# A change to a kernel

A Trainium2 kernel in Tile for eight cores. Each change is traced through the code before it is run; then its result is given, and at the end why.

## The inputs

From the reference program:

~~~python
D_MODEL = 1024
BATCH = 1
SEQ = 1024
DEPTH = 1
A_WIDTH = D_MODEL // 2
A_HEAD = 64
A_HEADS = A_WIDTH // A_HEAD
A_DECAY_RANK = 64
A_ICLR_RANK = 64
A_GATE_RANK = 128
GN_EPS = 64e-5
B_WIDTH = D_MODEL // 2
B_BLOCKS = 8
B_BLOCK = B_WIDTH // B_BLOCKS
CONV_WIDTH = 4
LRU_C = 8.0
IN_COLS = 3 * A_WIDTH + 2 * B_WIDTH + 2 * D_MODEL
N_GROUPS = 4
EXPERTS_PER_GROUP = 8
N_EXPERTS = N_GROUPS * EXPERTS_PER_GROUP
TOP_K = 2
D_EXPERT = 256
EPS = 1e-6
kernel_name = 'hybrid_rwkv7_rglru_hmoe_adaln'
~~~

The reference program's inputs, by name, type and shape, before any split over the cores:

~~~text
x: bfloat16 [1, 1024, 1024]
c: bfloat16 [1, 1024]
w_ada: bfloat16 [1, 1024, 6144]
b_ada: bfloat16 [1, 6144]
g_mix: bfloat16 [1, 1024]
w_in: bfloat16 [1, 1024, 4608]
mu_rkv: bfloat16 [1, 1536]
mu_wag: bfloat16 [1, 3, 1024]
w0: bfloat16 [1, 512]
w1: bfloat16 [1, 1024, 64]
w2: bfloat16 [1, 64, 512]
a0: bfloat16 [1, 512]
a1: bfloat16 [1, 1024, 64]
a2: bfloat16 [1, 64, 512]
g1: bfloat16 [1, 1024, 128]
g2: bfloat16 [1, 128, 512]
k_k: bfloat16 [1, 512]
k_a: bfloat16 [1, 512]
r_k: bfloat16 [1, 8, 64]
lnx_g: bfloat16 [1, 512]
lnx_b: bfloat16 [1, 512]
conv_w: bfloat16 [1, 4, 1, 512]
conv_b: bfloat16 [1, 512]
w_rgate: bfloat16 [1, 8, 64, 64]
b_rgate: bfloat16 [1, 512]
w_igate: bfloat16 [1, 8, 64, 64]
b_igate: bfloat16 [1, 512]
lam: bfloat16 [1, 512]
p_a: bfloat16 [1, 512, 1024]
p_b: bfloat16 [1, 512, 1024]
w_out: bfloat16 [1, 1024, 1024]
g_ffn: bfloat16 [1, 1024]
w_rg: bfloat16 [1, 1024, 4]
b_rg: bfloat16 [1, 4]
w_re: bfloat16 [1, 1024, 32]
b_re: bfloat16 [1, 32]
w1e: bfloat16 [1, 32, 1024, 256]
w3e: bfloat16 [1, 32, 1024, 256]
w2e: bfloat16 [1, 32, 256, 1024]
g_final: bfloat16 [1024]
w_ada_f: bfloat16 [1024, 2048]
b_ada_f: bfloat16 [2048]
~~~

## The kernel

This version passes the check below. Parts that the changes do not touch are left out, as marked.

~~~python
import math
from concourse import mybir
import concourse.bass as bass
from concourse.libnrt import PhysicalAddress
from concourse.replica_groups import get_dma_mask_from_physical, logical_to_physical_core_id
from concourse.kernels.custom_comms.mesh import tile_mesh_alltoall_device, tile_mesh_allgather_device
A = mybir.AluOpType
F = mybir.ActivationFunctionType
BF = mybir.dt.bfloat16
F32 = mybir.dt.float32
I32 = mybir.dt.int32
U32 = mybir.dt.uint32
ALLC = ("core_a", "core_b", "hbm")
G8 = [list(range(8))]
CW = 0.5 * math.exp(-0.5)
OFFS = {'Aak': 20512,
 'Arb': 166944,
 'Ark': 168992,
 'Bt': 177184,
 'FT': 171040,
 'Gs': 140288,
 'H8': 88576,
 'Kt': 179232,
 'Lh': 32768,
 'M': 129024,
 'N': 148480,
 'No32': 162848,
 'No64': 164896,
 'Nt': 160800,
 'Pa': 195616,
 'Pb': 160800,
 'Pi': 61536,
 'Pm': 150528,
 'Psi': 146432,
 'Q0': 193568,
 'Q1': 197664,
 'Q2': 171040,
 'Qt0': 195616,
 'Qt1': 199712,
 'Qt2': 146432,
 'R': 146432,
 'Ro': 30816,
 'Sc': 28736,
 'St': 81920,
 'T1': 171040,
 'T1t': 173088,
 'T2': 201760,
 'T3': 160800,
 'T4': 173088,
 'T5': 148480,
 'T5t': 197664,
 'T6t': 162848,
 'Tt2': 148480,
 'Tt3': 129024,
 'Tt4': 193568,
 'Vt': 175136,
 'W': 86528,
 'X': 142336,
 'Y': 152608,
 'Y0': 158752,
 'ar': 138240,
 'av': 131072,
 'b16': 81504,
 'b1hl': 127136,
 'b2row': 36864,
 'b32': 142336,
 'bb': 28736,
 'bias': 211104,
 'blk': 208032,
 'bon': 129024,
 'bq': 146432,
 'brf': 210336,
 'brt': 25216,
 'bt0': 62304,
 'bt1': 62816,
 'bt_': 53344,
 'btmp': 28992,
 'bu0': 62560,
 'bu1': 63072,
 'c4': 44032,
 'ca': 37216,
 'cen': 133632,
 'chl': 181280,
 'csum': 38912,
 'cur': 45088,
 'cv': 210752,
 'cwa': 43008,
 'cws': 50240,
 'cwt': 44288,
 'cwv': 44160,
 'cx': 31808,
 'dg': 114688,
 'dl': 20544,
 'eg': 36864,
 'eid': 38912,
 'eidi': 50304,
 'eps': 211072,
 'ev': 16384,
 'fo0': 38912,
 'fo1': 39936,
 'fs': 102400,
 'fsq': 30720,
 'g1row': 126976,
 'g2row': 32768,
 'g2s': 143744,
 'gat': 154656,
 'gb': 152608,
 'gbn': 138240,
 'gbs': 33184,
 'gc': 36960,
 'ge': 36864,
 'gf': 33152,
 'gg': 131072,
 'gl': 156704,
 'gq': 32896,
 'h2b': 40960,
 'h2t': 32768,
 'hb': 203808,
 'heT0': 49152,
 'heT1': 49664,
 'hhl': 134144,
 'hin': 211200,
 'ho': 16416,
 'id2': 209376,
 'idb': 208864,
 'idf': 207520,
 'idx': 50176,
 'io11': 210944,
 'io128': 133120,
 'io20': 210848,
 'j128': 210496,
 'jofs': 211168,
 'k2': 156704,
 'kf': 18464,
 'kkn': 22592,
 'kt_': 18464,
 'la': 26688,
 'lane': 35968,
 'lg': 53344,
 'lm': 44032,
 'lnb': 160800,
 'lnk': 20544,
 'lp': 30784,
 'lt': 40960,
 'lv': 86016,
 'lw': 18464,
 'lwF': 61536,
 'm01': 140288,
 'm018': 210624,
 'm1g': 63328,
 'm1s': 61792,
 'm1t': 36896,
 'm2g': 210144,
 'm2s': 65536,
 'm2t': 4096,
 'm4': 44288,
 'mNb': 142592,
 'mT32': 143104,
 'mT64': 143360,
 'mTR': 80480,
 'mTb': 142848,
 'mg': 81920,
 'mhalf': 81888,
 'mhl': 90112,
 'minc': 81248,
 'mix': 122880,
 'mk': 138240,
 'mlow': 61792,
 'mod1': 127008,
 'mod2': 140288,
 'mt': 133632,
 'mup': 62048,
 'nid': 79968,
 'oh': 32768,
 'onesb': 209632,
 'onesf': 207008,
 'pab': 32768,
 'rbias': 131072,
 'rcv': 0,
 'rkk': 160800,
 'rs0': 127168,
 'rstd': 127200,
 'rt': 44416,
 'rv': 34816,
 's1': 127104,
 's2row': 38912,
 'sc_': 32768,
 'sdat': 35712,
 'sfrow': 36864,
 'sge': 32896,
 'sh01': 131072,
 'sh10': 83968,
 'shrow': 34816,
 'slot': 33024,
 'sq2': 98304,
 'sqd': 134144,
 'sqk': 22592,
 'sqs': 122912,
 'ss': 127072,
 'ssum': 35712,
 'sv': 2048,
 't8': 44480,
 'ta': 24640,
 'tg': 114688,
 'th0': 47104,
 'th1': 48128,
 'th_c': 37184,
 'thr': 211136,
 'ti': 129024,
 'tile_f': 36000,
 'tl': 27712,
 'tmq0': 24640,
 'tmq1': 20544,
 'tmq2': 22560,
 'toh': 35520,
 'tr': 0,
 'ustr': 209888,
 'v1a': 61536,
 'v1b': 209120,
 'v1t': 208544,
 'v1u': 88064,
 'v2': 81760,
 'v2d': 28736,
 'vals': 35904,
 'vc': 36896,
 'vct': 37152,
 'vid': 211008,
 'w13': 0,
 'w2a': 65536,
 'w2s': 143616,
 'wa1': 32800,
 'wa2': 32800,
 'wgc0': 81920,
 'wgc1': 90112,
 'wgc2': 98304,
 'wgc3': 106496,
 'whi': 74848,
 'win': 69728,
 'wl': 118816,
 'wlo': 129024,
 'wout': 49152,
 'wrf': 205856,
 'wrg': 80992,
 'wrs': 138240,
 'wrt': 24640,
 'x1T': 32768,
 'x1t': 94208,
 'xT': 0,
 'x_sb': 16416,
 'xc': 24640,
 'xc2': 26688,
 'xch': 16416,
 'xg0': 181280,
 'xg1': 183328,
 'xg2': 185376,
 'xg3': 187424,
 'xg4': 189472,
 'xgT0': 38912,
 'xgT1': 40960,
 'xm0': 24640,
 'xm1': 114688,
 'xm2': 118784,
 'xo': 28736,
 'xown': 191520,
 'ya': 88064,
 'yb': 162848,
 'yc': 81920,
 'yrv': 122880,
 'ysd': 142336,
 'ysq': 164896,
 'yt0': 43008,
 'yt1': 45056,
 'zer': 158752}
def input_shard_spec():
    c1 = (None, ALLC)
    return {
        "w0": c1, "a0": c1, "k_k": c1, "k_a": c1, "r_k": (None, ALLC, None), "lnx_g": c1, "lnx_b": c1,
        "conv_w": (None, None, None, ALLC), "conv_b": c1, "b_rgate": c1, "b_igate": c1, "lam": c1,
        "w2": (None, None, ALLC), "a2": (None, None, ALLC), "g2": (None, None, ALLC),
        "w_rgate": (None, ALLC, None, None), "w_igate": (None, ALLC, None, None),
    }
def kernel(tc, ins, outs):
    nc = tc.nc
    V, S, PE, PL, SY = nc.vector, nc.scalar, nc.tensor, nc.gpsimd, nc.sync
    pid = nc.partition_id()
    ins = {k: v[:] for k, v in ins.items()}
    outs = [o[:] for o in outs]
    with tc.sbuf_pool(name="sb", bufs=1) as sb, tc.psum_pool(name="ps", bufs=8) as pp:
        def T(name, shape, dt=F32):
            return sb.tile(shape, dt, name=name, tag=name, offset=OFFS[name])
        ps_n = [0]
        def PS(dt=F32):
            ps_n[0] += 1
            return pp.tile([128, 512 if dt == F32 else 1024], dt, name="ps%d" % ps_n[0], tag="ps")
        H = [slice(0, 64), slice(64, 128)]
        mm = PE.matmul
        with tc.manual_schedule():
            row = lambda ap: ap.flatten().rearrange("(r c) -> r c", c=128)
            off = {}
            def vec_tile(name, src, eng):
                o = 0
                t = T(name, [sum(k for _, k in src), 128], BF)
                for n, k in src:
                    off[n] = (name, o)
                    eng.dma_start(out=t[o:o + k, :], in_=row(ins[n]))
                    o += k
                return t
            vc = vec_tile("vc", [("c", 8)], SY)
            wa1 = T("wa1", [128, 8, 256], BF)
            wada = ins["w_ada"][0].rearrange("(k p) c -> p k c", p=128)
            S.dma_start(out=wa1[:], in_=wada[:, :, bass.ds(pid * 256, 256)])
            x_sb = T("x_sb", [128, 8, 1024], BF)
            def xload(i):
                SY.dma_start(out=x_sb[:, 2 * i:2 * i + 2, :], in_=ins["x"][0, i * 256:(i + 1) * 256, :].rearrange("(a p) d -> p a d", p=128))
            xload(0)
            v1a = vec_tile("v1a", [("g_mix", 8), ("b_ada", 48), ("mu_wag", 24)], SY)
            xload(1)
            m1s = T("m1s", [128, 2])
            wv = ins["w_in"][0].rearrange("(k p) c -> p k c", p=128)
            win = T("win", [128, 8, 5, 64], BF)
            wl = T("wl", [128, 8, 256], BF)
            def late_loads():
                gate = nc.dram_tensor("gate_m1", [128, 2], F32)
                SY.dma_start(out=gate[:], in_=m1s[:])
                for q in (0, 1):
                    SY.dma_start(out=win[:, :, q, :], in_=wv[:, :, bass.ds(pid * 64 + 512 * q, 64)])
                xload(2)
                xload(3)
                for n, lo, hi in (("w1", 0, 64), ("a1", 64, 128), ("g1", 128, 256)):
                    SY.dma_start(out=wl[:, :, lo:hi], in_=ins[n][0].rearrange("(k p) c -> p k c", p=128))
                for q in (3, 2, 4):
                    SY.dma_start(out=win[:, :, q, :], in_=wv[:, :, bass.ds(pid * 64 + 512 * q, 64)])
# ... lines 333 to 346 left out
            V.memset(xT[:, :, 0:1], 0.0)
            cur = T("cur", [128, 4, 516])
            V.memset(cur[0:64, :, 0:4], 0.0)
            idb = T("idb", [128, 128], BF)
            V.tensor_copy(idb[:], idf[:])
# ... lines 352 to 358 left out
            VCA = lambda n, lo, hi: (v1t if off[n][0] == "v1a" else v1u)[:, off[n][1] + lo:off[n][1] + hi]
            VC = lambda n, j=0: VCA(n, 8 * j, 8 * j + 8)
# ... lines 361 to 366 left out
            V.tensor_copy(chl[:, :, 0], ca[:])
            V.tensor_tensor(chl[:, :, 1], ca[:], chl[:, :, 0], A.subtract)
            def xtrans(i):
                pt = PS(BF)
                for k in range(8):
                    PE.transpose(pt[:, k * 128:(k + 1) * 128], x_sb[:, i, k * 128:(k + 1) * 128], idb[:])
                V.tensor_copy(xT[:, :, 1 + i * 128:1 + (i + 1) * 128], pt[:].rearrange("p (k c) -> p k c", k=8))
# ... lines 374 to 376 left out
            def xsq(i, eng):
                if eng is S:
                    S.activation(sqs[:], x_sb[:, i, :], F.Square, accum_out=ss[:, i:i + 1])
                else:
                    V.scalar_tensor_tensor(sqd[:], x_sb[:, i, :], 1.0, x_sb[:, i, :], A.mult, A.mult, accum_out=ss[:, i:i + 1])
# ... lines 382 to 402 left out
            for i, n in enumerate(v2n):
                c2[n] = i
                SY.dma_start(out=v2[i:i + 1, :], in_=ins[n].flatten().rearrange("(r c) -> r c", c=64))
            c2["conv"] = 11
            SY.dma_start(out=v2[11:15, :], in_=ins["conv_w"][0, :, 0, :])
            c2["mu"] = 15
# ... lines 409 to 468 left out
            V.scalar_tensor_tensor(mT32[:], mup[:], -1.0, b32f, A.mult, A.mult)
            V.scalar_tensor_tensor(mT64[:], mup[:], -1.0, mT32[:], A.mult, A.subtract)
            V.tensor_tensor(mT32[:], mT32[:], mTb[:], A.subtract)
            V.tensor_scalar(mTR[:, 0, :], mup[:], -1.0, None, A.mult)
            V.tensor_copy(mTR[:, 1, :], minc[:])
# ... lines 474 to 479 left out
            V.tensor_copy(b1hl[:, :, 0], b1)
            V.tensor_tensor(b1hl[:, :, 1], b1, b1hl[:, :, 0], A.subtract)
            whi = T("whi", [128, 8, 320], BF)
            wlo = T("wlo", [128, 8, 320], BF)
            def wscale(k, lo, hi):
                wk = win[:, k, lo:hi, :].rearrange("p q c -> p (q c)")
                S.activation(whi[:, k, lo * 64:hi * 64], wk, F.Copy, scale=s1[:, k:k + 1])
                V.scalar_tensor_tensor(wlo[:, k, lo * 64:hi * 64], wk, s1[:, k:k + 1], whi[:, k, lo * 64:hi * 64], A.mult, A.subtract)
            for k in range(4):
                wscale(k, 0, 2)
            for i in range(4, 8):
                xtrans(i)
                wscale(i, 0, 2)
            gb = T("gb", [128, 512])
            def project_units(q):
                pq = PS()
                n = 0
                for k in range(8):
                    for w in (whi, wlo):
                        for h in range(2):
                            mm(pq[H[h], :], w[:, k, q * 64:(q + 1) * 64], xT[:, k, 1 + h * 512:1 + (h + 1) * 512], start=n == 0, stop=n == 15)
                        n += 1
                    yield pq
            def adv(g, n):
                for _ in range(n):
                    p = next(g)
                return p
            def project(q):
                return adv(project_units(q), 8)
            def ev_mul(q, pq):
                V.tensor_tensor(cur[:, q, 4:516], pq[:], R[:], A.mult)
            def ev_bias(q):
                S.activation(cur[:, q, 4:516], cur[:, q, 4:516], F.Identity, bias=bias[:, q:q + 1])
            def ev_halo(q):
                V.tensor_copy(cur[64:128, q, 0:4], cur[0:64, q, 512:516])
            def evict(q, pq):
                ev_mul(q, pq)
                ev_bias(q)
                ev_halo(q)
# ... lines 519 to 545 left out
            R = T("R", [128, 512])
# ... lines 547 to 559 left out
            for kk in K2:
                V.tensor_tensor(ho[:, kk, 0], ho[:, kk, 0], mk[:, bass.ds(pid * 128, 1)].to_broadcast([128, 4]), A.mult)
                V.tensor_tensor(dl[:, kk, :], ho[:, kk, 0:128], ho[:, kk, 1:129], A.subtract)
            for j, kr in ((0, range(0, 4)), (0, range(4, 8)), (2, range(4, 8))):
                for k in kr:
# ... lines 565 to 577 left out
            def lora(kk):
                for j in (1, 0):
                    for k in range(kk.start, kk.stop):
                        mm(pL[H[j], 0:128], lwF[:, k, H[j]], xm[j][:, k, :], start=k == 0, stop=k == 7)
                for k in range(kk.start, kk.stop):
                    mm(pG_[:, 0:128], lwF[:, k, 128:256], xm[2][:, k, :], start=k == 0, stop=k == 7)
# ... lines 584 to 588 left out
            V.tensor_copy(bt[:], pb[:, 0:10])
            bias = T("bias", [128, 5])
            bv = bt[:].rearrange("p (a b) -> p a b", b=2)
            V.tensor_tensor(bias[:], bv[:, :, 0], bv[:, :, 1], A.add)
            pv2 = PS(BF)
            PE.transpose(pv2[:, 0:18], v2d[:], idb[0:18, 0:18])
            lora(K2[1])
            ev_mul(1, pq1)
            ev_bias(1)
            cv = T("cv", [128, 18])
            V.tensor_copy(cv[:], pv2[:, 0:18])
            CV = lambda n, j=0: cv[:, c2[n] + j:c2[n] + j + 1]
            cx = T("cx", [128, 16])
            V.tensor_scalar(cx[:, 0:3], cv[:, c2["mu"]:c2["mu"] + 3], -1.0, 1.0, A.mult, A.add)
            ev_mul(0, pq0)
            ev_bias(0)
            mix = T("mix", [128, 3, 512])
            rr_, kk_, vv_ = mix[:, 0, :], mix[:, 1, :], mix[:, 2, :]
            tmqs = {}
            def mix_a(q):
                tmqs[q] = T("tmq%d" % q, [128, 512])
                S.activation(tmqs[q][:], cur[:, q, 4:516], F.Copy, scale=cx[:, q:q + 1])
            def mix_b(q):
                V.scalar_tensor_tensor(mix[:, q, :], cur[:, q, 3:515], CV("mu", q), tmqs[q][:], A.mult, A.add)
            def mixq(q):
                mix_a(q)
                mix_b(q)
            la = T("la", [128, 2, 128])
            lp = T("lp", [128, 2, 2, 128], BF)
            S.activation(la[0:64, 0, :], pL[0:64, 0:128], F.Tanh)
            V.tensor_copy(la[64:128, 0, :], pL[64:128, 0:128])
            V.tensor_copy(lp[:, 0, 0], la[:, 0])
            V.tensor_tensor(lp[:, 1, 0], la[:, 0], lp[:, 0, 0], A.subtract)
            ev_halo(1)
            mix_a(1)
            S.activation(la[:, 1, :], pG_[:, 0:128], F.Tanh, scale=0.5)
            V.tensor_scalar(la[:, 1, :], la[:, 1, :], 0.5, 0.5, A.mult, A.add)
            V.tensor_copy(lp[:, 0, 1], la[:, 1])
            V.tensor_tensor(lp[:, 1, 1], la[:, 1], lp[:, 0, 1], A.subtract)
            lcc.remote_dma_broadcast_einops(lg[:], lp[:].rearrange("p a b c -> p (a b c)"), remote_sem=lcc.sems[0], repeat="R P F -> S P R F")
            lcc.wait_inc(lcc.sems[0], 16, acquire=[lg[:]])
            lctx.__exit__(None, None, None)
            lgv = lg[:].rearrange("p r (a b c) -> p r a b c", a=2, b=2)
            S.preload_act_table_set("natural_log_exp_and_others")
            mix_b(1)
            pq3u = project_units(3)
            adv(pq3u, 3)
            sqk = T("sqk", [128, 512])
            S.activation(sqk[:], kk_, F.Square, scale=CV("k_k"))
            pkk = PS()
            mm(pkk[:], blk[:], sqk[:], start=True, stop=True)
            pq3 = adv(pq3u, 5)
            V.tensor_scalar(cx[:, 3:5], cv[:, c2["w0"]:c2["w0"] + 2], 0.5, None, A.mult)
            V.tensor_scalar(cx[:, 5:6], CV("k_a"), 0.5, None, A.mult)
            V.tensor_scalar(cx[:, 6:7], CV("k_a"), -0.5, 1.0, A.mult, A.add)
            V.tensor_scalar(cx[:, 7:9], cv[:, c2["b_rgate"]:c2["b_rgate"] + 2], 0.5, None, A.mult)
            tl = T("tl", [128, 4])
            V.tensor_scalar(tl[:, 3:4], CV("lam"), -1.0, 0.0, A.mult, A.max)
            ev_halo(0)
            mix_a(0)
            S.activation(tl[:, 0:1], CV("lam"), F.Abs)
            S.activation(tl[:, 1:2], tl[:, 0:1], F.Exp, scale=-1.0)
            S.activation(tl[:, 2:3], tl[:, 1:2], F.Ln, bias=1.0)
            mix_b(0)
            lnk = T("lnk", [128, 512])
            S.activation(lnk[:], pkk[:], F.Ln, bias=eps[:, 0:1])
            S.activation(lnk[:], lnk[:], F.Exp, scale=-0.5)
            S.preload_act_table_set("exp_and_others")
            V.tensor_tensor(cx[:, 9:10], tl[:, 2:3], tl[:, 3:4], A.add)
            V.tensor_scalar(cx[:, 9:10], cx[:, 9:10], 4.0, None, A.mult)
            hhl = T("hhl", [128, 2, 8, 128], BF)
            V.tensor_copy(hhl[:, 0], ho[:, :, 1:129])
            V.tensor_tensor(hhl[:, 1], ho[:, :, 1:129], hhl[:, 0], A.subtract)
            kkn = T("kkn", [128, 512])
            V.scalar_tensor_tensor(kkn[:], kk_, CV("k_k"), lnk[:], A.mult, A.mult)
            pq2u = project_units(2)
            adv(pq2u, 4)
            evict(3, pq3)
            xc = T("xc", [128, 512])
            xc2 = T("xc2", [128, 512])
            V.tensor_scalar(xc[:], cur[:, 3, 4:516], CV("conv", 3), CV("conv_b"), A.mult, A.add)
            V.scalar_tensor_tensor(xc2[:], cur[:, 3, 3:515], CV("conv", 2), xc[:], A.mult, A.add)
            V.scalar_tensor_tensor(xc[:], cur[:, 3, 2:514], CV("conv", 1), xc2[:], A.mult, A.add)
            V.scalar_tensor_tensor(xc2[:], cur[:, 3, 1:513], CV("conv", 0), xc[:], A.mult, A.add)
            xch = T("xch", [128, 2, 512], BF)
            S.copy(xch[:, 0, :], xc2[:])
            tg = T("tg", [128, 16, 128])
            def gate_units():
                for b in range(4):
                    pgt = PS()
                    for j in range(4):
                        n = 0
                        for k in range(8):
                            for l in range(2):
                                mm(pgt[:, j * 128:(j + 1) * 128], wgc[b][:, k, j * 128:(j + 1) * 128], hhl[:, l, k, :], start=n == 0, stop=n == 15)
                                n += 1
                                if n % 4 == 0:
                                    gdone[b] = (pgt, b * 16 + j * 4 + n // 4)
                                    yield
            gdone = {}
            gu = gate_units()
            def fill(n):
                for _ in range(n):
                    next(gu, None)
            def gate_tanh(b):
                S.activation(tg[:, b * 4:b * 4 + 4, :].rearrange("p a t -> p (a t)"), gdone[b][0][:], F.Tanh, scale=0.5)
            pz, pa, pgg = PS(), PS(), PS()
            for h in range(2):
                for l in range(2):
                    rr = slice(h * 4, h * 4 + 4)
                    mm(pz[H[h], :], w2s[0:64, :], lgv[0:64, rr, l, 0, :], start=l == 0, stop=l == 1)
            for h in range(2):
                for l in range(2):
                    rr = slice(h * 4, h * 4 + 4)
                    mm(pa[H[h], :], w2s[64:128, :], lgv[64:128, rr, l, 0, :], start=l == 0, stop=l == 1)
                    mm(pgg[H[h], :], g2s[:], lgv[:, rr, l, 1, :], start=l == 0, stop=l == 1)
            pq2 = adv(pq2u, 4)
            pq4u = project_units(4)
            lw = T("lw", [128, 8, 64])
            fl = lambda t: t[:].rearrange("p c t -> p (c t)")
            S.activation(fl(lw), pz[:], F.Tanh, scale=0.5, bias=cx[:, 3:4])
            ta = T("ta", [128, 512])
            S.activation(ta[:], pa[:], F.Tanh, scale=0.5, bias=cx[:, 4:5])
            V.tensor_scalar(lw[:], lw[:], 1.0, None, A.add)
            Sc = T("Sc", [128, 8, 64])
            V.tensor_tensor_scan(fl(Sc), m01[:].rearrange("p c t -> p (c t)"), fl(lw), 0.0, A.mult, A.add)
            Pm = T("Pm", [128, 8, 65])
            V.memset(Pm[:, :, 0:1], 1.0)
            Pi = T("Pi", [128, 8, 64])
            S.activation(Pi[:], Sc[:], F.Exp, scale=CW)
            S.activation(Pm[:, :, 1:65], Sc[:], F.Exp, scale=-CW)
            gat = T("gat", [128, 512])
            S.copy(gat[:], pgg[:])
            c8 = lambda ap: ap.rearrange("p (c t) -> p c t", c=8)
            kf = T("kf", [128, 512])
            PL.tensor_scalar(kf[:], ta[:], cx[:, 5:6], cx[:, 6:7], A.mult, A.add)
            k2 = T("k2", [128, 512])
            PL.tensor_tensor(k2[:], kk_, kf[:], A.mult)
            bb = T("bb", [128, 512])
            V.scalar_tensor_tensor(bb[:], ta[:], 1.0, kkn[:], A.add, A.mult)
            bt_ = T("bt_", [128, 8, 64])
            V.scalar_tensor_tensor(bt_[:], c8(bb[:]), 0.5, Pi[:], A.mult, A.mult)
            ar = T("ar", [128, 8, 2, 64])
            V.tensor_tensor(ar[:, :, 0, :], c8(kkn[:]), Pm[:, :, 0:64], A.mult)
            V.tensor_tensor(ar[:, :, 1, :], c8(rr_), Pm[:, :, 1:65], A.mult)
            kt_ = T("kt_", [128, 8, 64])
            V.tensor_tensor(kt_[:], c8(k2[:]), Pi[:], A.mult)
            V.tensor_tensor(xch[:, 1, :], xc2[:], xch[:, 0, :], A.subtract)
            wrt = T("wrt", [128, 8, 36], BF)
            SY.dma_start(out=wrt[:, :, 0:4], in_=ins["w_rg"][0].rearrange("(k p) c -> p k c", p=128))
            SY.dma_start(out=wrt[:, :, 4:36], in_=ins["w_re"][0].rearrange("(k p) c -> p k c", p=128))
            brt = T("brt", [1, 36], BF)
            SY.dma_start(out=brt[:, 0:4], in_=ins["b_rg"])
            SY.dma_start(out=brt[:, 4:36], in_=ins["b_re"])
            hall = nc.dram_tensor("hall", [1024, 1024], BF)
            ybuf = nc.dram_tensor("ybuf", [1024, 1024], BF)
            zer = T("zer", [128, 1024], BF)
            def prod(width, lhs, rhs):
                nb = (8 * width) // 512
                ts = [PS() for _ in range(nb)]
                per = 512 // width
                for c in range(8):
                    for h in range(2):
                        mm(ts[c // per][H[h], (c % per) * width:(c % per + 1) * width], lhs(c, h), rhs(c, h), start=True, stop=True)
                return ts
            bt_l = lambda c, h: bt_[H[h], c, :]
            kt_l = lambda c, h: kt_[H[h], c, :]
            ar_l = lambda c, h: ar[H[h], c, :, :].rearrange("p a t -> p (a t)")
            a_l = lambda c, h: ar[H[h], c, 0, :]
            idh = lambda c, h: idf[H[h], H[h]]
            nidh = lambda c, h: nid[H[h], H[h]]
            m8 = lambda m: m[:].unsqueeze(1).to_broadcast([128, 8, 64])
            p8 = lambda p: p[:].rearrange("p (c t) -> p c t", c=8)
            sq = lambda t: (lambda c, h: t[H[h], c, :])
            pN = prod(64, a_l, bt_l)[0]
            N = T("N", [128, 8, 64])
            V.tensor_tensor(N[:], p8(pN), m8(mNb), A.mult)
            pTR = prod(128, bt_l, ar_l)
            Nt = T("Nt", [128, 8, 64])
            No32 = T("No32", [128, 8, 64])
            No64 = T("No64", [128, 8, 64])
            Arb = T("Arb", [128, 8, 64])
            Aak = T("Aak", [128, 8, 64])
            Ark = T("Ark", [128, 8, 64])
            m4 = lambda m: m[:].unsqueeze(1).to_broadcast([128, 4, 64])
            for b in range(2):
                p4 = pTR[b][:].rearrange("p (c a t) -> p c a t", c=4, a=2)
                V.tensor_tensor(Nt[:, b * 4:b * 4 + 4, :], p4[:, :, 0, :], m4(mTb), A.mult)
                V.tensor_tensor(No32[:, b * 4:b * 4 + 4, :], p4[:, :, 0, :], m4(mT32), A.mult)
                V.tensor_tensor(No64[:, b * 4:b * 4 + 4, :], p4[:, :, 0, :], m4(mT64), A.mult)
                V.tensor_tensor(Arb[:, b * 4:b * 4 + 4, :], p4[:, :, 1, :], m4(minc), A.mult)
            T1 = T("T1", [128, 8, 64])
            T1t = T("T1t", [128, 8, 64])
            V.tensor_tensor(T1[:], N[:], m8(id2), A.add)
            V.tensor_tensor(T1t[:], Nt[:], m8(id2), A.add)
            pKR = prod(128, kt_l, ar_l)
            mneg = mTR[:, 0, :]
            for b in range(2):
                p4 = pKR[b][:].rearrange("p (c a t) -> p c a t", c=4, a=2)
                V.tensor_tensor(Aak[:, b * 4:b * 4 + 4, :], p4[:, :, 0, :], mneg.unsqueeze(1).to_broadcast([128, 4, 64]), A.mult)
                V.tensor_tensor(Ark[:, b * 4:b * 4 + 4, :], p4[:, :, 1, :], m4(minc), A.mult)
            Vt = T("Vt", [128, 8, 64])
            Bt = T("Bt", [128, 8, 64])
            Kt = T("Kt", [128, 8, 64])
            X = T("X", [128, 8, 128])
            v8 = vv_.rearrange("p (c t) -> p c t", c=8)
            S.copy(Bt[:], p8(prod(64, bt_l, idh)[0]))
            S.copy(Kt[:], p8(prod(64, kt_l, idh)[0]))
            S.copy(X[:, :, 0:64], p8(prod(64, a_l, nidh)[0]))
            evict(2, pq2)
            mixq(2)
            pq4 = adv(pq4u, 8)
            V.tensor_tensor(gb[:], pq4[:], R[:], A.mult)
            fill(4)
            S.copy(Vt[:], p8(prod(64, lambda c, h: v8[H[h], c, :], idh)[0]))
            pg = [PS(), PS()]
            for j in range(2):
                for h in range(2):
                    for l in range(2):
                        mm(pg[j][H[h], :], wrg[H[h], j, :], xch[H[h], l, :], start=l == 0, stop=l == 1)
            pm2 = PS()
            for i in range(6):
                for k in range(8):
                    mm(pm2[:, 2 * i:2 * i + 2], wa2[:, k, i * 128:(i + 1) * 128], chl[:, k, :], start=k == 0, stop=k == 7)
            S.copy(X[:, :, 64:128], p8(prod(64, sq(Aak), sq(Vt))[0]))
            wrf = T("wrf", [128, 8, 36])
            PL.tensor_copy(wrf[:], wrt[:])
            brf = T("brf", [1, 36])
            PL.tensor_copy(brf[:], brt[:])
            PL.memset(zer[:], 0.0)
            SY.dma_start(out=ybuf[:].rearrange("(r p) d -> p r d", p=128), in_=zer[:].unsqueeze(1).to_broadcast([128, 8, 1024]))
            onesb = T("onesb", [128, 128], BF)
            PL.memset(onesb[:], 1.0)
            ustr = T("ustr", [128, 128], BF)
            PL.affine_select(ustr[:], onesb[:], [[1, 128]], A.is_gt, 0.0, base=0, channel_multiplier=-1)
            PL.tensor_tensor(ustr[:], ustr[:], onesb[:], A.subtract)
            thr = T("thr", [128, 7])
            PL.iota(thr[:], [[128, 7]], base=128, channel_multiplier=0, allow_small_or_imprecise_dtypes=True)
            io11 = T("io11", [128, 11])
            PL.iota(io11[:], [[128, 11]], base=1, channel_multiplier=0, allow_small_or_imprecise_dtypes=True)
            io128 = T("io128", [128, 128])
            PL.iota(io128[:], [[1, 128]], base=0, channel_multiplier=0, allow_small_or_imprecise_dtypes=True)
            io20 = T("io20", [128, 20])
            PL.iota(io20[:], [[1, 20]], base=0, channel_multiplier=0, allow_small_or_imprecise_dtypes=True)
            vid = T("vid", [128, 8, 2])
            PL.iota(vid[:, :, 0], [[0, 8]], base=0, channel_multiplier=1, allow_small_or_imprecise_dtypes=True)
            PL.iota(vid[:, :, 1], [[128, 8]], base=-4096, channel_multiplier=0, allow_small_or_imprecise_dtypes=True)
            j128 = T("j128", [128, 4, 8])
            PL.iota(j128[:], [[128, 4], [0, 8]], base=1, channel_multiplier=0, allow_small_or_imprecise_dtypes=True)
            jofs = T("jofs", [128, 4])
            PL.iota(jofs[:], [[128, 4]], base=-384, channel_multiplier=0, allow_small_or_imprecise_dtypes=True)
            m018 = T("m018", [128, 4, 8])
            PL.memset(m018[:], 1.0)
            PL.memset(m018[:, :, 0:1], 0.0)
            NX = 5
            xgs = [T("xg%d" % i, [128, 1024], BF) for i in range(NX)]
            for t in xgs:
                PL.memset(t[:], 0.0)
            cen = T("cen", [128, 128])
            V.scalar_tensor_tensor(cen[:], blk[:], -1.0 / 64, idf[:], A.mult, A.add)
            tr = T("tr", [128, 512])
            ti = T("ti", [128, 512])
            S.activation(tr[:], pg[0][:], F.Tanh, scale=0.5, bias=cx[:, 7:8])
            S.activation(ti[:], pg[1][:], F.Tanh, scale=0.5, bias=cx[:, 8:9])
            sv = T("sv", [128, 512])
            V.tensor_scalar(sv[:], tr[:], cx[:, 9:10], cx[:, 9:10], A.mult, A.add)
            V.scalar_tensor_tensor(ti[:], ti[:], 1.0, xc2[:], A.add, A.mult)
            tsv = tr
            S.activation(tsv[:], sv[:], F.Tanh)
            av = T("av", [128, 512])
            S.activation(av[:], sv[:], F.Exp, scale=-1.0)
            bq = T("bq", [128, 512])
            V.tensor_tensor(bq[:], av[:], av[:], A.mult)
            V.scalar_tensor_tensor(bq[:], bq[:], 1.0, tsv[:], A.add, A.mult)
            m2t = T("m2t", [128, 12])
            V.tensor_copy(m2t[:], pm2[:, 0:12])
            m2v = m2t[:].rearrange("p (a b) -> p a b", b=2)
            m2s = T("m2s", [128, 6])
            V.tensor_tensor(m2s[:], m2v[:, :, 0], m2v[:, :, 1], A.add)
            m2g = T("m2g", [128, 8, 6])
            tile_mesh_allgather_device(tc, m2g[:], m2s[:], "R P F -> S P R F", replica_groups=G8)
            fill(4)
            pab = T("pab", [128, 8, 1024], BF)
            SY.dma_start(out=pab[0:64, :, :], in_=ins["p_a"][0].rearrange("(r c) d -> c r d", c=64))
            SY.dma_start(out=pab[64:128, :, :], in_=ins["p_b"][0].rearrange("(r c) d -> c r d", c=64))
            wout = T("wout", [128, 8, 1024], BF)
            SY.dma_start(out=wout[:], in_=ins["w_out"][0].rearrange("(k p) c -> p k c", p=128))
            w13 = T("w13", [128, 4, 8, 512], BF)
            w2a = T("w2a", [128, 4, 2, 1024], BF)
            for j in range(4):
                SY.dma_start(out=w13[:, j, :, 0:256], in_=ins["w1e"][0][bass.ds(pid + 8 * j, 1)].rearrange("o (k p) f -> p (o k) f", p=128))
                SY.dma_start(out=w13[:, j, :, 256:512], in_=ins["w3e"][0][bass.ds(pid + 8 * j, 1)].rearrange("o (k p) f -> p (o k) f", p=128))
                SY.dma_start(out=w2a[:, j], in_=ins["w2e"][0][bass.ds(pid + 8 * j, 1)].rearrange("o (k p) f -> p (o k) f", p=128))
            xown = T("xown", [128, 1024], BF)
            SY.dma_start(out=xown[:], in_=ins["x"][0, bass.ds(pid * 128, 128), :])
            def tt(name):
                return T(name, [128, 8, 64])
            Q, Qt, Tc, Tt = N, Nt, T1, T1t
            for j in range(4):
                if j < 3:
                    Q2, Q2t = tt("Q%d" % j), tt("Qt%d" % j)
                    S.copy(Q2[:], p8(prod(64, sq(Qt), sq(Q))[0]))
                    S.copy(Q2t[:], p8(prod(64, sq(Q), sq(Qt))[0]))
                if j:
                    Tn, Ttn = tt("T%d" % (j + 1)), tt("Tt%d" % (j + 1))
                    V.tensor_tensor(Tn[:], p8(prod(64, sq(Qt), sq(Tc))[0]), Tc[:], A.add)
                    V.tensor_tensor(Ttn[:], p8(prod(64, sq(Q), sq(Tt))[0]), Tt[:], A.add)
                    Tc, Tt = Tn, Ttn
                if j == 1:
                    lnb = T("lnb", [128, 512])
                    S.preload_act_table_set("natural_log_exp_and_others")
                    S.activation(lnb[:], bq[:], F.Ln, bias=eps[:, 1:2])
                    S.activation(lnb[:], lnb[:], F.Exp, scale=0.5)
                    V.scalar_tensor_tensor(ti[:], ti[:], 0.5, lnb[:], A.mult, A.mult)
                    hb = T("hb", [128, 512])
                    V.tensor_tensor_scan(hb[0:64, :], av[0:64, :], ti[0:64, :], 0.0, A.mult, A.add)
                    hin = T("hin", [128, 1])
                    V.tensor_copy(hin[64:128, :], hb[0:64, 511:512])
                    V.tensor_tensor_scan(hb[64:128, :], av[64:128, :], ti[64:128, :], hin[64:128, :], A.mult, A.add)
                Q, Qt = Q2, Q2t
            Pa = tt("Pa")
            S.copy(Pa[:], p8(prod(64, sq(No32), sq(Tc))[0]))
            T5, T5t = tt("T5"), tt("T5t")
            fill(2)
            V.tensor_tensor(T5[:], p8(prod(64, sq(Tt), sq(Pa))[0]), Tc[:], A.add)
            V.tensor_tensor(T5t[:], p8(prod(64, sq(Pa), sq(Tt))[0]), Tt[:], A.add)
            Pb = tt("Pb")
            S.copy(Pb[:], p8(prod(64, sq(No64), sq(T5))[0]))
            fill(2)
            T6t = tt("T6t")
            V.tensor_tensor(T6t[:], p8(prod(64, sq(Pb), sq(T5t))[0]), T5t[:], A.add)
            def bcast(name, j0, dt):
                t = T(name, [128, 1024], dt)
                for b in range(2):
                    px = PS()
                    for j in range(4):
                        sel = idb[0:48, j0 + b * 4 + j:j0 + b * 4 + j + 1].to_broadcast([48, 128])
                        mm(px[:, j * 128:(j + 1) * 128], sel, mt[:, 0, :], start=True, stop=dt == BF)
                        if dt == F32:
                            mm(px[:, j * 128:(j + 1) * 128], sel, mt[:, 1, :], start=False, stop=True)
                    S.copy(t[:, b * 512:(b + 1) * 512], px[:])
                return t
            M = T("M", [128, 8, 128])
            fill(2)
            pM = prod(128, sq(T6t), sq(X))
            for b in range(2):
                (S.copy if b else V.tensor_copy)(M[:, b * 4:b * 4 + 4, :], pM[b][:].rearrange("p (c t) -> p c t", c=4))
            fill(2)
            m1_l = lambda c, h: M[H[h], c, 0:64]
            m2_l = lambda c, h: M[H[h], c, 64:128]
            FT = tt("FT")
            V.tensor_tensor(FT[:], p8(prod(64, m1_l, sq(Bt))[0]), m8(id2), A.add)
            def prod2(l1, r1, l2, r2):
                p = PS()
                for c in range(8):
                    for h in range(2):
                        o = p[H[h], c * 64:(c + 1) * 64]
                        mm(o, l1(c, h), r1(c, h), start=True, stop=False)
                        mm(o, l2(c, h), r2(c, h), start=False, stop=True)
                return p
            Psi = T("Psi", [128, 8, 128])
            PL.memset(Psi[:], 0.0)
            V.tensor_tensor(Psi[:, :, 64:128], p8(prod2(sq(Bt), m2_l, sq(Kt), sq(Vt))), Pm[:, :, 64:65].to_broadcast([128, 8, 64]), A.mult)
            rkk = T("rkk", [128, 512])
            V.scalar_tensor_tensor(rkk[:], rr_, CV("r_k"), k2[:], A.mult, A.mult)
            W = tt("W")
            V.tensor_tensor(W[:], p8(prod(64, m1_l, sq(Arb))[0]), ar[:, :, 1, :], A.add)
            Y0 = T("Y0", [128, 512])
            S.copy(Y0[:], prod2(m2_l, sq(Arb), sq(Vt), sq(Ark))[:])
            ysd = T("ysd", [128, 8, 2, 128], BF)
            def ysplit(src, dp, h, lo_eng):
                d = ysd[H[dp], h * 4:h * 4 + 4, :, :]
                s4 = src[H[h], :].rearrange("p (r t) -> p r t", r=4)
                S.copy(d[:, :, 0, :], s4)
                if h == dp:
                    V.tensor_tensor(d[:, :, 1, :], s4, d[:, :, 0, :], A.subtract)
                else:
                    f = T("sh%d%d" % (dp, h), [128, 512])
                    S.copy(f[H[dp], :], src[H[h], :])
                    V.tensor_tensor(d[:, :, 1, :], f[H[dp], :].rearrange("p (r t) -> p r t", r=4), d[:, :, 0, :], A.subtract)
            gl = T("gl", [128, 512])
            S.activation(gl[:], gb[:], F.Gelu_apprx_tanh, bias=bias[:, 4:5])
            gate_tanh(0)
            S.preload_act_table_set("natural_log_exp_and_others")
            St = T("St", [128, 9, 128])
            V.memset(St[:, 0, :], 0.0)
            V.tensor_copy(St[:, 0, 0:64], id2[:])
            pG = PS()
            pY = PS()
            bon = T("bon", [128, 512])
            gg = T("gg", [128, 512])
# ... lines 980 to 982 left out
            for c in range(8):
# ... lines 984 to 997 left out
                if c == 4:
                    V.tensor_scalar(gg[:], gat[:], CV("lnx_g"), None, A.mult)
                if c == 5:
                    V.scalar_tensor_tensor(gbn[:], bon[:], CV("lnx_b"), gat[:], A.add, A.mult)
                if c == 6:
                    V.tensor_copy(Gs[64:128, 0:448], pG[64:128, 0:448])
# ... lines 1004 to 1008 left out
            Y = T("Y", [128, 512])
# ... lines 1010 to 1032 left out
            V.tensor_copy(mt[:, 0, :], pmt[0:48, 0:128])
            V.tensor_tensor(mt[:, 1, :], pmt[0:48, 0:128], mt[:, 0, :], A.subtract)
            ysplit(yb, 1, 0, None)
            ysplit(yb, 1, 1, None)
# ... lines 1037 to 1066 left out
            for b in range(2):
# ... lines 1068 to 1080 left out
                V.tensor_tensor(mg[:, sl, :], mg[:, sl, :], mgb[:, sl, :], A.add)
                S.copy(mhl[:, 0, sl, :], mg[:, sl, :])
                V.tensor_tensor(mhl[:, 1, sl, :], mg[:, sl, :], mhl[:, 0, sl, :], A.subtract)
            x1t = T("x1t", [128, 1024])
            for b in range(2):
# ... lines 1086 to 1120 left out
            V.max(t8[:], lm[:])
            V.tensor_tensor(rt[:, 4:5], t8[:, 1:2], t8[:, 0:1], A.subtract)
            S.activation(rt[:, 5:6], rt[:, 4:5], F.Exp)
            b2row = bcast("b2row", 8, BF)
# ... lines 1125 to 1153 left out
            V.tensor_copy(vals[:, :, 2], csum[:])
            V.tensor_tensor(vals[:, :, 3], csum[:], vals[:, :, 2], A.subtract)
            sc_ = T("sc_", [128, 4, 8])
            V.tensor_tensor_scan(sc_[:].rearrange("p j r -> p (j r)"), m018[:].rearrange("p j r -> p (j r)"), pc[:, 32:64], 0.0, A.mult, A.add)
# ... lines 1158 to 1165 left out
            V.tensor_tensor_scan(gc[:, 1:5], onesf[:, 0:4], gf[:], 0.0, A.mult, A.add)
            gb = T("gbs", [128, 4])
            V.scalar_tensor_tensor(gb[:], gc[:, 0:4], 128.0, jofs[:], A.mult, A.subtract)
            sge = T("sge", [128, 4, 8])
            V.scalar_tensor_tensor(sge[:], slot[:], 128.0, gb[:].unsqueeze(2).to_broadcast([128, 4, 8]), A.is_ge, A.mult)
            V.tensor_tensor(slot[:], slot[:], j128[:], A.add)
            V.tensor_tensor(slot[:], slot[:], sge[:], A.add)
# ... lines 1173 to 1178 left out
            tile_f = T("tile_f", [128, 8])
            V.tensor_tensor(tile_f[:], ssum[:], lane[:], A.subtract)
            toh = T("toh", [128, 8, 11], BF)
            V.tensor_tensor(toh[:], tile_f[:].unsqueeze(2).to_broadcast([128, 8, 11]), io11[:].unsqueeze(1).to_broadcast([128, 8, 11]), A.is_equal)
# ... lines 1183 to 1207 left out
            def egather(i):
                PL.indirect_dma_start(xgs[i % NX][:], None, hall[:], bass.IndirectOffsetOnAxis(ap=idx[:, i:i + 1], axis=0), bounds_check=1023, oob_is_err=False)
            ew = {}
            scat = []
            def estage_t(i):
                sfx = "%d" % (i % 2)
                xg = xgs[i % NX]
                pt = PS(BF)
                for k in range(8):
                    PE.transpose(pt[:, k * 128:(k + 1) * 128], xg[:, k * 128:(k + 1) * 128], idb[:])
                xgT = T("xgT" + sfx, [128, 1024], BF)
                V.tensor_copy(xgT[:, 0:512], pt[:, 0:512])
                S.copy(xgT[:, 512:1024], pt[:, 512:1024])
                e = slice(i, i + 1) if i < 4 else bass.ds(PE.value_load(eidi[0:1, i - 4:i - 3], min_val=0, max_val=3), 1)
                ew[i] = (xgT, e)
# ... lines 1223 to 1261 left out
            def overflow(lo, hi):
                for i in range(lo, hi):
                    egather(i)
                estage_t(lo)
                for i in range(lo, hi):
                    if i + 1 < hi:
                        estage_t(i + 1)
                    estage_h(i)
                    estage_y(i)
# ... lines 1271 to 1297 left out
            def route(arm):
                r = arm.logical % 8
                ph = lambda q: logical_to_physical_core_id(arm.logical - r + q, arm.node_id_4)
                return r, ph
# ... lines 1302 to 1319 left out
~~~

## The check

Each version is built for the chip and then run in the instruction-level simulator with its race detector on. The run must end, and the outputs must be finite and agree with the reference within bounds. A version can fail by a data race, a semaphore race, a deadlock, NaN or inf, wrong values, a read of memory that it has not written, or a refusal by the build. The simulator fills memory that was never written with NaN and refuses most reads of bytes that still belong to an earlier tile. Tile gives a tile its slot at its first write; tiles of one tag take their slots in the order in which the code first writes them, while other ready work may be reordered; a deadlock over slots is found when the kernel is built.

## Change 1, to the kernel above

~~~diff
--- before.py
+++ after.py
@@ -668,10 +668,7 @@
             xc2 = T("xc2", [128, 512])
             V.tensor_scalar(xc[:], cur[:, 3, 4:516], CV("conv", 3), CV("conv_b"), A.mult, A.add)
             V.scalar_tensor_tensor(xc2[:], cur[:, 3, 3:515], CV("conv", 2), xc[:], A.mult, A.add)
-            V.scalar_tensor_tensor(xc[:], cur[:, 3, 2:514], CV("conv", 1), xc2[:], A.mult, A.add)
-            V.scalar_tensor_tensor(xc2[:], cur[:, 3, 1:513], CV("conv", 0), xc[:], A.mult, A.add)
             xch = T("xch", [128, 2, 512], BF)
-            S.copy(xch[:, 0, :], xc2[:])
             tg = T("tg", [128, 16, 128])
             def gate_units():
                 for b in range(4):
@@ -712,6 +709,8 @@
             V.tensor_scalar(lw[:], lw[:], 1.0, None, A.add)
             Sc = T("Sc", [128, 8, 64])
             V.tensor_tensor_scan(fl(Sc), m01[:].rearrange("p c t -> p (c t)"), fl(lw), 0.0, A.mult, A.add)
+            bb = T("bb", [128, 512])
+            V.scalar_tensor_tensor(bb[:], ta[:], 1.0, kkn[:], A.add, A.mult)
             Pm = T("Pm", [128, 8, 65])
             V.memset(Pm[:, :, 0:1], 1.0)
             Pi = T("Pi", [128, 8, 64])
@@ -724,8 +723,6 @@
             PL.tensor_scalar(kf[:], ta[:], cx[:, 5:6], cx[:, 6:7], A.mult, A.add)
             k2 = T("k2", [128, 512])
             PL.tensor_tensor(k2[:], kk_, kf[:], A.mult)
-            bb = T("bb", [128, 512])
-            V.scalar_tensor_tensor(bb[:], ta[:], 1.0, kkn[:], A.add, A.mult)
             bt_ = T("bt_", [128, 8, 64])
             V.scalar_tensor_tensor(bt_[:], c8(bb[:]), 0.5, Pi[:], A.mult, A.mult)
             ar = T("ar", [128, 8, 2, 64])
@@ -733,7 +730,8 @@
             V.tensor_tensor(ar[:, :, 1, :], c8(rr_), Pm[:, :, 1:65], A.mult)
             kt_ = T("kt_", [128, 8, 64])
             V.tensor_tensor(kt_[:], c8(k2[:]), Pi[:], A.mult)
-            V.tensor_tensor(xch[:, 1, :], xc2[:], xch[:, 0, :], A.subtract)
+            V.scalar_tensor_tensor(xc[:], cur[:, 3, 2:514], CV("conv", 1), xc2[:], A.mult, A.add)
+            V.scalar_tensor_tensor(xc2[:], cur[:, 3, 1:513], CV("conv", 0), xc[:], A.mult, A.add)
             wrt = T("wrt", [128, 8, 36], BF)
             SY.dma_start(out=wrt[:, :, 0:4], in_=ins["w_rg"][0].rearrange("(k p) c -> p k c", p=128))
             SY.dma_start(out=wrt[:, :, 4:36], in_=ins["w_re"][0].rearrange("(k p) c -> p k c", p=128))
@@ -781,6 +779,8 @@
             T1t = T("T1t", [128, 8, 64])
             V.tensor_tensor(T1[:], N[:], m8(id2), A.add)
             V.tensor_tensor(T1t[:], Nt[:], m8(id2), A.add)
+            S.copy(xch[:, 0, :], xc2[:])
+            V.tensor_tensor(xch[:, 1, :], xc2[:], xch[:, 0, :], A.subtract)
             pKR = prod(128, kt_l, ar_l)
             mneg = mTR[:, 0, :]
             for b in range(2):
@@ -797,8 +797,6 @@
             S.copy(X[:, :, 0:64], p8(prod(64, a_l, nidh)[0]))
             evict(2, pq2)
             mixq(2)
-            pq4 = adv(pq4u, 8)
-            V.tensor_tensor(gb[:], pq4[:], R[:], A.mult)
             fill(4)
             S.copy(Vt[:], p8(prod(64, lambda c, h: v8[H[h], c, :], idh)[0]))
             pg = [PS(), PS()]
@@ -894,6 +892,10 @@
                     V.tensor_tensor(Tn[:], p8(prod(64, sq(Qt), sq(Tc))[0]), Tc[:], A.add)
                     V.tensor_tensor(Ttn[:], p8(prod(64, sq(Q), sq(Tt))[0]), Tt[:], A.add)
                     Tc, Tt = Tn, Ttn
+                if j < 2:
+                    pq4 = adv(pq4u, 4)
+                if j == 2:
+                    V.tensor_tensor(gb[:], pq4[:], R[:], A.mult)
                 if j == 1:
                     lnb = T("lnb", [128, 512])
                     S.preload_act_table_set("natural_log_exp_and_others")
~~~

### Trace

1. Hunks in order.
 - The last two conv taps (`xc`, `xc2`) and `S.copy(xch[:, 0, :], xc2[:])` leave their early place.
 - `bb` moves up to just after the scan that writes `Sc`.
 - Its old lines go.
 - The two conv taps reappear after `kt_`, and the `xch[:, 1]` subtract leaves.
 - The `xch` copy and subtract reappear after `T1t`.
 - `pq4 = adv(pq4u, 8)` and the `gb` multiply leave their place before `fill(4)`.
 - They reappear in the j loop: 4 units at j=0, 4 at j=1, `gb` at j=2.
 - `OFFS` is not altered. Buffers: `xc`, `xc2`, `xch`, `bb`, `Sc`, `ta`, `R`, `gb`, `xT`, `whi`, `wlo`, PSUM tag "ps".

2. Operand legality. Every moved instruction keeps its operands, shapes and engine. The `gb` multiply has one PSUM input, `pq4[:]`, so the Trainium skill's limit of one PSUM tensor input per VectorE instruction is kept. `bb` still comes after the tanh that writes `ta` and after `kkn`. H does not arise from operands.

3. Does the late conv still own its bytes? `xc` is [128,512] F32, 2048 bytes at 24640, so 24640..26688. `ta` has the same 24640 and size. `S.activation(ta[:], pa[:], ...)` is its first write and still stands early. Formerly the last access of `xc` was the fourth tap, before that write. Now the fourth tap, `V.scalar_tensor_tensor(xc2[:], cur[:, 3, 1:513], CV("conv", 0), xc[:], ...)`, comes after `kt_`, far behind the first write of `ta`.

4. Consequence of step 3. `ta` can have its bytes only when all accessors of `xc` are done, the moved V taps included. On V, a strict FIFO, `bb` stands ahead of those taps and reads `ta`. So the tanh on S waits for the taps, the taps stand behind `bb`, and `bb` waits for the tanh. That is a cycle on every schedule, because `tc.manual_schedule()` keeps the written order. If the write of `ta` were let through instead, the tap would use bytes that had passed to another tile.

5. `bb` against `Sc`. Both lie at 28736 with 2048 bytes (`[128, 8, 64]` F32 = `[128, 512]` F32). The scan writes `Sc`, then `bb` takes the bytes, and only afterwards do `S.activation(Pi[:], Sc[:], ...)` and the `Pm` exponential read `Sc`. `bb` must wait for the `Pm` exponential. `V.memset(Pm[:, :, 0:1], 1.0)`, which V holds behind `bb`, writes only column 0 of `Pm`, and the exponential writes the other columns. So the overlap only makes `bb` wait for the two exponentials.

6. `xc2` and `xch` after the move. `xc2` covers 26688..28736; the visible tiles there (`la`, `tl`) end earlier, and `wrt` covers only 24640..25216. `xch` at 16416..18464 ends where `kf` and `kt_` begin. The copy and subtract still precede `mm(pg[j][H[h], :], wrg..., xch...)`. Nothing wrong here beyond `xc`.

7. Deferred projection inputs. `project_units(4)` reads `xT` at 0 (8 × 1025 × 2 = 16400 bytes), `whi` at 74848..79968 and `wlo` at 129024..134144. Before the j loop the code writes `tr` at 0, `sv` at 2048 and `w13` at 0..32768 over `xT`, `w2a` from 65536 over `whi`, and `ti` at 129024 and `av` at 131072 over `wlo`. The matmuls at j=0 and j=1 therefore read tiles whose bytes have been claimed.

8. `R` for `gb`. `R` occupies 146432..148480. `bq` has the same offset and is written before the loop, while `V.tensor_tensor(gb[:], pq4[:], R[:], A.mult)` now follows at j=2. Both instructions are on V, so `bq` would have to wait for an instruction behind it on its own queue. Another cycle.

9. Is the PSUM tag overfilled? After `pq4` opens at j=0 there are four products at j=1 and four at j=2 before `gb` reads it: eight further tiles. In the passing code the gate tile opened by `fill(4)` stays open across many more than eight "ps" tiles, until `gate_tanh(0)`, while freed banks circulate. With slots drawn from a free pool, `pq4` and the gate tile hold two banks and the short-lived products share six. Bank use leads to no failure.

10. Weighing. The lifetimes in steps 3, 7 and 8 no longer fit the fixed offsets. The first met is `ta` waiting for `xc`, whose later accesses wait for `ta`. Slots are given at first write and slot cycles are found at the build, so a deadlock ranks first. The competing form is a refused access to bytes held by another tile, G, if an overlapping write were admitted. The forecast is failure by deadlock.

Verdict before the run: it deadlocks (chance of passing: 3 in 100).

### Result

The version deadlocked.

~~~text
concourse.bass_interp.DeadlockException: Deadlock detected!
Tile ta_825 (needed by I-826, InstActivation from kernel.py::708) is waiting for a slot of tag 'ta' (without tag= or offset=, a tile's tag is its name) of pool 'sb' (bufs=1); live tiles on the bytes of that tag's free slots: xc_786.
If tiles on the same bytes must be live at the same time, give one of them other bytes, for example with offset= or a larger ring window.
Core 0, ins I-831, InstTensorScalarPtr from kernel.py::713 deadlocked waiting for instruction I-826, InstActivation from kernel.py::708 to complete in instruction I-831
Core 0, ins I-833, InstMemset from kernel.py::715 deadlocked waiting for instruction I-831, InstTensorScalarPtr from kernel.py::713 to start in instruction I-833
Core 0, ins I-835, InstActivation from kernel.py::717 deadlocked waiting for instruction I-826, InstActivation from kernel.py::708 to start in instruction I-835
Core 0, ins I-836, InstActivation from kernel.py::718 deadlocked waiting for instruction I-835, InstActivation from kernel.py::717 to start in instruction I-836
Core 0, ins I-838, InstTensorCopy from kernel.py::720 deadlocked waiting for instruction I-836, InstActivation from kernel.py::718 to start in instruction I-838
Core 0, ins I-840, InstTensorScalarPtr from kernel.py::723 deadlocked waiting for instruction I-826, InstActivation from kernel.py::708 to complete in instruction I-840
Core 0, ins I-842, InstTensorTensor from kernel.py::725 deadlocked waiting for instruction I-840, InstTensorScalarPtr from kernel.py::723 to complete in instruction I-842
Core 0, ins I-844, InstTensorScalarPtr from kernel.py::727 deadlocked waiting for instruction I-835, InstActivation from kernel.py::717 to complete in instruction I-844
Core 0, ins I-844, InstTensorScalarPtr from kernel.py::727 deadlocked waiting for instruction I-831, InstTensorScalarPtr from kernel.py::713 to complete in instruction I-844
Core 0, ins I-844, InstTensorScalarPtr from kernel.py
~~~

## Trying a fix

Steps 3 and 4 found it: ta_825, first written by I-826 (line 708), waits for xc_786; I-831 (line 713) is `bb`. The message is cut. Give `xc` and `bb` bytes idle before `No32` and `Nt`; steps 7 and 8 require an earlier `pq4`.

~~~diff
--- before.py
+++ after.py
@@ -65,5 +65,5 @@
  'b2row': 36864,
  'b32': 142336,
- 'bb': 28736,
+ 'bb': 160800,
  'bias': 211104,
  'blk': 208032,
@@ -248,5 +248,5 @@
  'xT': 0,
  'x_sb': 16416,
- 'xc': 24640,
+ 'xc': 162848,
  'xc2': 26688,
  'xch': 16416,
@@ -810,4 +810,6 @@
                     mm(pm2[:, 2 * i:2 * i + 2], wa2[:, k, i * 128:(i + 1) * 128], chl[:, k, :], start=k == 0, stop=k == 7)
             S.copy(X[:, :, 64:128], p8(prod(64, sq(Aak), sq(Vt))[0]))
+            pq4 = adv(pq4u, 8)
+            V.tensor_tensor(gb[:], pq4[:], R[:], A.mult)
             wrf = T("wrf", [128, 8, 36])
             PL.tensor_copy(wrf[:], wrt[:])
@@ -893,8 +895,4 @@
                     V.tensor_tensor(Ttn[:], p8(prod(64, sq(Q), sq(Tt))[0]), Tt[:], A.add)
                     Tc, Tt = Tn, Ttn
-                if j < 2:
-                    pq4 = adv(pq4u, 4)
-                if j == 2:
-                    V.tensor_tensor(gb[:], pq4[:], R[:], A.mult)
                 if j == 1:
                     lnb = T("lnb", [128, 512])
~~~

`bb` ends at `bt_` and `xc` at the fourth tap, both before V writes `Nt` and `No32`, so neither new place closes a cycle. The projection stays behind the `Vt` and `X` products but ahead of `tr`, `ti`, `av`, `bq` and `w13`. At that point `pg`, `pm2`, the gate tile and `pq4` hold five of eight banks. The remaining risk is an unseen tile on 160800..164896 or a left-out use; the listed offsets make that unlikely. Chance of passing: 91 in 100.

The patched version passed the check.

The run confirms that the build orders every instruction and the outputs agree; the patched version was not run on a chip. It does not test the `OFFS` lines or the `pq4` hunk alone. The patch cures the fault: `xc` and `bb` get bytes free for their lifetimes. It gives up the place of the `pq4` projection inside the j loop, and keeps the later taps, the later `xch` and the earlier `bb`. The forecast's remark on left-out uses was a guess.

## Why change 1 failed

The deciding rule, that a tile takes its bytes at its first write and only once earlier tiles there are released, comes from the check's text and the message. Before the change, the tap with `CV("conv", 0)` stood ahead of the tanh that first writes `ta`, so sharing an offset was harmless.

On a chip. The build stops while the instructions are being ordered, so no program exists and nothing reaches a chip.

The trace in hindsight. The forecast was right; steps 3 and 4 decided it, and the message names the same pair.

The `Sc`/`bb` overlap of step 5 was not reached (not run). The patched version lacks it, since `bb` sits at 160800..162848 and `Sc` stays at 28736..30784. The deferred projection of step 7 and the `R`/`bq` cycle of step 8 were not reached either (not run). The patched version lacks both, since `pq4` and `gb` come right after the copy into `X[:, :, 64:128]`, before `tr`, `ti`, `av` and `bq` are written. Step 7 is wrong that the matmuls would read bytes already claimed. Tile keeps the first writes of overlapping tiles in program order, and each waits for the last use of the earlier tile, so the tanh that writes `tr` would wait for the matmuls on `xT`. Those at j=1 stand on the TensorE queue behind products that read `Q0` and `Qt0`, which S copies after that tanh, so step 7 too would be a slot cycle. Step 9's bank count was not tested, because the patched version no longer opens `pq4` in the j loop.

To carry over. When an instruction is moved later in a manually scheduled kernel with fixed offsets, list every tile first written between its old and new place and compare byte ranges with each operand of the moved line. Take the operands whose own tiles were first written before the new tile. The first write of an overlapping new tile then waits for the moved line. It is a cycle if the moved line in turn waits for that write: because the write, or a read of the new tile, stands earlier on the moved line's own queue, or through a chain over other queues. Otherwise the overlap only makes the new tile wait.
